# Overlap of the latent-query normalisation statistic with the first query up-projection tiles, and an earlier start for each rope-rotation matmul

A Trainium2 kernel in raw Bass, reviewed for correctness before it was run.

## The reference

~~~python
import math
import jax, jax.numpy as jnp
from jax import lax
import numpy as np
D_MODEL = 1024
BATCH = 1
SEQ = 512
DEPTH = 2
DEC_BATCH = 8
DEC_SEQ = 4
PAST_LEN = 4096
PAGE_SIZE = 128
N_A_LAYERS = DEPTH // 2
N_B_LAYERS = DEPTH - N_A_LAYERS
GLA_HEADS = 4
GLA_DK = (D_MODEL // 2) // GLA_HEADS
GLA_DV = D_MODEL // GLA_HEADS
GLA_GATE_RANK = 16
GLA_GATE_TEMP = 16.0
GLA_CHUNK = 64
MLA_HEADS = 8
MLA_NOPE = 128
MLA_ROPE = 64
MLA_V = 128
MLA_Q_RANK = 384
MLA_KV_RANK = 256
ROPE_THETA = 10000.0
Q_BLOCK = 128
FFN_DIM = 2816
CONV_W = 3
EPS = 1e-6
kernel_name = 'yoco_gla_mla_convffn_step'
def rmsnorm(x, g):
    xf = x.astype(jnp.float32)
    y = xf * lax.rsqrt(jnp.mean(xf * xf, axis=-1, keepdims=True) + EPS)
    return (y * g.astype(jnp.float32)).astype(x.dtype)
def rope(x, pos):
    half = x.shape[-1] // 2
    inv = ROPE_THETA ** (-jnp.arange(half, dtype=jnp.float32) / half)
    ang = pos.astype(jnp.float32)[:, None] * inv[None, :]
    ang = ang.reshape((ang.shape[0],) + (1,) * (x.ndim - 3) + (half,))
    cos, sin = jnp.cos(ang), jnp.sin(ang)
    xf = x.astype(jnp.float32)
    x1, x2 = xf[..., :half], xf[..., half:]
    return jnp.concatenate([x1 * cos - x2 * sin, x2 * cos + x1 * sin], axis=-1).astype(x.dtype)
def gla_recurrence(q, k, v, lg, s0):
    B, T, H, _ = q.shape
    C = math.gcd(T, GLA_CHUNK)
    N = T // C
    def to_chunks(a):
        return a.reshape(B, N, C, H, a.shape[-1]).transpose(1, 0, 3, 2, 4).astype(jnp.float32)
    tril = jnp.tril(jnp.ones((C, C), dtype=bool))
    def step(S, inp):
        qc, kc, vc, gc = inp
        b = jnp.cumsum(gc, axis=2)
        b_last = b[:, :, -1:, :]
        qe = qc * jnp.exp(b)
        ke = kc * jnp.exp(-b)
        A = jnp.where(tril, jnp.einsum('bhtk,bhsk->bhts', qe, ke), 0.0)
        o = jnp.einsum('bhts,bhsv->bhtv', A, vc) + jnp.einsum('bhtk,bhkv->bhtv', qe, S)
        S_new = jnp.swapaxes(jnp.exp(b_last), -1, -2) * S + jnp.einsum(
            'bhsk,bhsv->bhkv', kc * jnp.exp(b_last - b), vc)
        return S_new, o
    S, o = lax.scan(step, s0.astype(jnp.float32), (to_chunks(q), to_chunks(k), to_chunks(v), to_chunks(lg)))
    o = o.transpose(1, 0, 3, 2, 4).reshape(B, T, H, v.shape[-1])
    return o.astype(v.dtype), S
def gla_mixer(h, s0, w_q, w_k, w_v, w_gk1, w_gk2, b_gk, w_r, g_norm, w_o):
    B, T, _ = h.shape
    q = (h @ w_q).reshape(B, T, GLA_HEADS, GLA_DK) * (GLA_DK ** -0.5)
    k = (h @ w_k).reshape(B, T, GLA_HEADS, GLA_DK)
    v = (h @ w_v).reshape(B, T, GLA_HEADS, GLA_DV)
    lg = jax.nn.log_sigmoid(((h @ w_gk1) @ w_gk2 + b_gk).astype(jnp.float32)) / GLA_GATE_TEMP
    lg = lg.reshape(B, T, GLA_HEADS, GLA_DK)
    o, s_new = gla_recurrence(q, k, v, lg, s0)
    o = rmsnorm(o, g_norm) * jax.nn.silu((h @ w_r).reshape(B, T, GLA_HEADS, GLA_DV))
    return o.reshape(B, T, GLA_HEADS * GLA_DV) @ w_o, s_new
def mla_attend(q_abs, q_rope, ckv, kr, q_pos, k_pos):
    B, T, H, R = q_abs.shape
    qb = math.gcd(T, Q_BLOCK)
    nb = T // qb
    scale = (MLA_NOPE + MLA_ROPE) ** -0.5
    def blocks(a):
        return jnp.moveaxis(a.reshape((B, nb, qb) + a.shape[2:]), 1, 0)
    def one_block(args):
        qa, qr, qp = args
        s = (jnp.einsum('bqhr,bkr->bhqk', qa, ckv) + jnp.einsum('bqhd,bkd->bhqk', qr, kr)).astype(jnp.float32) * scale
        s = jnp.where((k_pos[None, :] <= qp[:, None])[None, None], s, -jnp.inf)
        pr = jax.nn.softmax(s, axis=-1).astype(ckv.dtype)
        return jnp.einsum('bhqk,bkr->bqhr', pr, ckv)
    o = lax.map(one_block, (blocks(q_abs), blocks(q_rope), q_pos.reshape(nb, qb)))
    return jnp.moveaxis(o, 0, 1).reshape(B, T, H, R)
def mla_mixer(h, q_pos, k_pos, ckv_all, kr_all, w_dq, q_norm, w_uq, w_uk, w_uv, w_o):
    B, T, _ = h.shape
    cq = rmsnorm(h @ w_dq, q_norm)
    q = (cq @ w_uq).reshape(B, T, MLA_HEADS, MLA_NOPE + MLA_ROPE)
    q_nope = q[..., :MLA_NOPE]
    q_rope = rope(q[..., MLA_NOPE:], q_pos)
    q_abs = jnp.einsum('bthn,rhn->bthr', q_nope, w_uk)
    o_lat = mla_attend(q_abs, q_rope, ckv_all, kr_all, q_pos, k_pos)
    o = jnp.einsum('bthr,rhv->bthv', o_lat, w_uv).reshape(B, T, MLA_HEADS * MLA_V)
    return o @ w_o
def conv_ffn(h, buf, w_gate, w_up, conv_w, conv_b, w_down):
    T = h.shape[1]
    u = h @ w_gate
    upad = jnp.concatenate([buf.astype(u.dtype), u], axis=1)
    c = conv_b + sum(conv_w[j] * upad[:, j:j + T] for j in range(CONV_W))
    y = (jax.nn.gelu(c) * (h @ w_up)) @ w_down
    return y, upad[:, -(CONV_W - 1):]
def trunk(x, gla_s0, conv_s0, past_ckv, past_kr, p):
    B, T, _ = x.shape
    n_past = past_ckv.shape[1]
    q_pos = n_past + jnp.arange(T, dtype=jnp.int32)
    k_pos = jnp.arange(n_past + T, dtype=jnp.int32)
    gla_states, conv_bufs = [], []
    ckv_new = kr_new = ckv_all = kr_all = None
    for l in range(DEPTH):
        h = rmsnorm(x, p['norm_mix_pre'][l])
        if l < N_A_LAYERS:
            mix, s_new = gla_mixer(h, gla_s0[l], p['gla_w_q'][l], p['gla_w_k'][l], p['gla_w_v'][l],
                                   p['gla_w_gk1'][l], p['gla_w_gk2'][l], p['gla_b_gk'][l],
                                   p['gla_w_r'][l], p['gla_norm'][l], p['gla_w_o'][l])
            gla_states.append(s_new)
        else:
            if l == N_A_LAYERS:
                hk = rmsnorm(x, p['mla_kv_src_norm'])
                ckv_new = rmsnorm(hk @ p['mla_w_dkv'], p['mla_kv_norm'])
                kr_new = rope(hk @ p['mla_w_kr'], q_pos)
                ckv_all = jnp.concatenate([past_ckv.astype(ckv_new.dtype), ckv_new], axis=1)
                kr_all = jnp.concatenate([past_kr.astype(kr_new.dtype), kr_new], axis=1)
            j = l - N_A_LAYERS
            mix = mla_mixer(h, q_pos, k_pos, ckv_all, kr_all, p['mla_w_dq'][j], p['mla_q_norm'][j],
                            p['mla_w_uq'][j], p['mla_w_uk'], p['mla_w_uv'], p['mla_w_o'][j])
        x = x + rmsnorm(mix, p['norm_mix_post'][l])
        h = rmsnorm(x, p['norm_ffn_pre'][l])
        f, buf = conv_ffn(h, conv_s0[l], p['ffn_w_gate'][l], p['ffn_w_up'][l], p['ffn_conv_w'][l],
                          p['ffn_conv_b'][l], p['ffn_w_down'][l])
        conv_bufs.append(buf)
        x = x + rmsnorm(f, p['norm_ffn_post'][l])
    return x, jnp.stack(gla_states), jnp.stack(conv_bufs), ckv_new, kr_new
def setup_inputs(seed: int = 0) -> dict:
    key = jax.random.key(seed)
    ks = iter(jax.random.split(key, 48))
    f32 = jnp.float32
    def nrm(shape, fan_in):
        return jax.random.normal(next(ks), shape, f32) * (fan_in ** -0.5)
    def gain(shape):
        return 1.0 + 0.05 * jax.random.normal(next(ks), shape, f32)
    n_pages = PAST_LEN // PAGE_SIZE
    n_used = DEC_BATCH * n_pages
    n_pool = n_used + max(1, n_used // 4)
    D, F = D_MODEL, FFN_DIM
    out = {}
    out['x_prompt'] = jax.random.normal(next(ks), (BATCH, SEQ, D), f32)
    out['x_sample'] = jax.random.normal(next(ks), (DEC_BATCH, DEC_SEQ, D), f32)
    out['state_gla'] = 0.5 * jax.random.normal(next(ks), (N_A_LAYERS, DEC_BATCH, GLA_HEADS, GLA_DK, GLA_DV), f32)
    out['state_ffn_conv'] = jax.random.normal(next(ks), (DEPTH, DEC_BATCH, CONV_W - 1, F), f32)
    out['cache_ckv'] = jax.random.normal(next(ks), (n_pool, PAGE_SIZE, MLA_KV_RANK), f32)
    out['cache_krope'] = jax.random.normal(next(ks), (n_pool, PAGE_SIZE, MLA_ROPE), f32)
    out['page_table'] = jax.random.permutation(next(ks), n_pool)[:n_used].reshape(DEC_BATCH, n_pages).astype(jnp.int32)
    out['norm_mix_pre'] = gain((DEPTH, D))
    out['norm_mix_post'] = gain((DEPTH, D))
    out['norm_ffn_pre'] = gain((DEPTH, D))
    out['norm_ffn_post'] = gain((DEPTH, D))
    out['ffn_w_gate'] = nrm((DEPTH, D, F), D)
    out['ffn_w_up'] = nrm((DEPTH, D, F), D)
    out['ffn_conv_w'] = nrm((DEPTH, CONV_W, F), CONV_W)
    out['ffn_conv_b'] = 0.02 * jax.random.normal(next(ks), (DEPTH, F), f32)
    out['ffn_w_down'] = nrm((DEPTH, F, D), F)
    A = N_A_LAYERS
    out['gla_w_q'] = nrm((A, D, GLA_HEADS * GLA_DK), D)
    out['gla_w_k'] = nrm((A, D, GLA_HEADS * GLA_DK), D)
    out['gla_w_v'] = nrm((A, D, GLA_HEADS * GLA_DV), D)
    out['gla_w_gk1'] = nrm((A, D, GLA_GATE_RANK), D)
    out['gla_w_gk2'] = nrm((A, GLA_GATE_RANK, GLA_HEADS * GLA_DK), GLA_GATE_RANK)
    out['gla_b_gk'] = 0.1 * jax.random.normal(next(ks), (A, GLA_HEADS * GLA_DK), f32)
    out['gla_w_r'] = nrm((A, D, GLA_HEADS * GLA_DV), D)
    out['gla_norm'] = gain((A, GLA_DV))
    out['gla_w_o'] = nrm((A, GLA_HEADS * GLA_DV, D), GLA_HEADS * GLA_DV)
    Bn = N_B_LAYERS
    out['mla_kv_src_norm'] = gain((D,))
    out['mla_w_dkv'] = nrm((D, MLA_KV_RANK), D)
    out['mla_kv_norm'] = gain((MLA_KV_RANK,))
    out['mla_w_kr'] = nrm((D, MLA_ROPE), D)
    out['mla_w_uk'] = nrm((MLA_KV_RANK, MLA_HEADS, MLA_NOPE), MLA_KV_RANK)
    out['mla_w_uv'] = nrm((MLA_KV_RANK, MLA_HEADS, MLA_V), MLA_KV_RANK)
    out['mla_w_dq'] = nrm((Bn, D, MLA_Q_RANK), D)
    out['mla_q_norm'] = gain((Bn, MLA_Q_RANK))
    out['mla_w_uq'] = nrm((Bn, MLA_Q_RANK, MLA_HEADS * (MLA_NOPE + MLA_ROPE)), MLA_Q_RANK)
    out['mla_w_o'] = nrm((Bn, MLA_HEADS * MLA_V, D), MLA_HEADS * MLA_V)
    return out
def reference(x_prompt, x_sample, state_gla, state_ffn_conv, cache_ckv, cache_krope, page_table,
              norm_mix_pre, norm_mix_post, norm_ffn_pre, norm_ffn_post,
              ffn_w_gate, ffn_w_up, ffn_conv_w, ffn_conv_b, ffn_w_down,
              gla_w_q, gla_w_k, gla_w_v, gla_w_gk1, gla_w_gk2, gla_b_gk, gla_w_r, gla_norm, gla_w_o,
              mla_kv_src_norm, mla_w_dkv, mla_kv_norm, mla_w_kr, mla_w_uk, mla_w_uv,
              mla_w_dq, mla_q_norm, mla_w_uq, mla_w_o):
    p = dict(norm_mix_pre=norm_mix_pre, norm_mix_post=norm_mix_post, norm_ffn_pre=norm_ffn_pre,
             norm_ffn_post=norm_ffn_post, ffn_w_gate=ffn_w_gate, ffn_w_up=ffn_w_up, ffn_conv_w=ffn_conv_w,
             ffn_conv_b=ffn_conv_b, ffn_w_down=ffn_w_down, gla_w_q=gla_w_q, gla_w_k=gla_w_k, gla_w_v=gla_w_v,
             gla_w_gk1=gla_w_gk1, gla_w_gk2=gla_w_gk2, gla_b_gk=gla_b_gk, gla_w_r=gla_w_r, gla_norm=gla_norm,
             gla_w_o=gla_w_o, mla_kv_src_norm=mla_kv_src_norm, mla_w_dkv=mla_w_dkv, mla_kv_norm=mla_kv_norm,
             mla_w_kr=mla_w_kr, mla_w_uk=mla_w_uk, mla_w_uv=mla_w_uv, mla_w_dq=mla_w_dq, mla_q_norm=mla_q_norm,
             mla_w_uq=mla_w_uq, mla_w_o=mla_w_o)
    bp = x_prompt.shape[0]
    gla0_p = jnp.zeros((N_A_LAYERS, bp, GLA_HEADS, GLA_DK, GLA_DV), jnp.float32)
    conv0_p = jnp.zeros((DEPTH, bp, CONV_W - 1, FFN_DIM), x_prompt.dtype)
    ckv0_p = jnp.zeros((bp, 0, MLA_KV_RANK), x_prompt.dtype)
    kr0_p = jnp.zeros((bp, 0, MLA_ROPE), x_prompt.dtype)
    y_prompt, gla_p, conv_p, ckv_p, kr_p = trunk(x_prompt, gla0_p, conv0_p, ckv0_p, kr0_p, p)
    bd = x_sample.shape[0]
    past_ckv = cache_ckv[page_table].reshape(bd, -1, MLA_KV_RANK)
    past_kr = cache_krope[page_table].reshape(bd, -1, MLA_ROPE)
    y_sample, gla_s, conv_s, ckv_s, kr_s = trunk(x_sample, state_gla, state_ffn_conv, past_ckv, past_kr, p)
    return (y_prompt, y_sample, gla_p, gla_s, conv_p, conv_s, ckv_p, ckv_s, kr_p, kr_s)
_drawn_inputs = setup_inputs
def setup_inputs(seed=0):
    import zlib
    import numpy as np
    out = dict(_drawn_inputs(seed))
    spreads = {}
    factors = {'ffn_conv_b': 3.292}
    for name, (base, spread) in spreads.items():
        noise = np.random.default_rng([zlib.crc32(name.encode()), seed]).standard_normal(out[name].shape)
        drawn = base * np.exp(spread * noise) if base else spread * noise
        out[name] = __import__('jax').numpy.asarray(drawn.astype(out[name].dtype))
    for name, factor in factors.items():
        out[name] = (out[name] * factor).astype(out[name].dtype)
    return out
~~~

## The kernel before

This version passed the check below.

Parts that the change does not touch are left out, as marked.

~~~python
import numpy as np
import concourse.bass as bass
from concourse import mybir
from contextlib import ExitStack
F32 = mybir.dt.float32
F32R = mybir.dt.float32r
U32 = mybir.dt.uint32
I32 = mybir.dt.int32
ALU = mybir.AluOpType
ACT = mybir.ActivationFunctionType
AX = mybir.AxisListType
P = 128
D = 1024
DC = D // P
SEQ, NSEQ, TS = 512, 8, 4
NS = NSEQ * TS
NT = SEQ + NS
HALF = NT // 2
DEPTH = 2
H_G, DK, DV = 4, 128, 256
CH = 64
NCH = SEQ // CH
TILES = SEQ // P
RANK = 16
GATE_TEMP = 16.0
H_M, NOPE, ROPE, VD = 8, 128, 64, 128
QR, KVR = 384, 256
QC, KC = QR // P, KVR // P
FF = 2816
FC = FF // P
PAST, PAGE = 4096, 128
NPG = PAST // PAGE
ROW = KVR + ROPE
EPS = 1e-6
SCALE = (NOPE + ROPE) ** -0.5
NEG = -1e30
SLOT = FC // 2 * P
GROUP = 4 * 4 * ROW
PCOL = {}
# ... lines 40 to 45 left out
NPAR = _n
PLAIN = 4
PAIRS = FC - PLAIN
GATE_UP = 2 * PLAIN + PAIRS
DIRECT = 2
# ... lines 51 to 54 left out
PRODUCTS = 7
# ... lines 56 to 63 left out
SQ_BASE = [0, 8, 16, 24, 32, 40, 42, 45, 53, 61]
SQ_LEN = [8, 8, 8, 8, 8, 2, 3, 8, 8, 8]
# ... lines 66 to 81 left out
def trunk_program(nc, io):
    ctx = ExitStack()
    with ctx:
        def sem(name):
            return ctx.enter_context(nc.semaphore(name))
# ... lines 87 to 117 left out
        Z = A0 + 34816
        GU = 3 * CH
        GW = TILES * GU + NS
# ... lines 121 to 130 left out
        GT = Z + 80768
# ... lines 132 to 140 left out
        S = at("S", GT + 8192, [P, H_G, DV])
# ... lines 142 to 156 left out
        E = Z + 95744
        US = 2 + SEQ
        UW = US + NSEQ * (2 + TS)
        CW = UW - 2
# ... lines 161 to 228 left out
        lin = ctx.enter_context(nc.psum_tensor("lin", [P, 4, 512], F32))
        px = ctx.enter_context(nc.psum_tensor("px", [P, 4, 512], F32))
# ... lines 231 to 272 left out
        OPS = 1 + PRODUCTS + FC
        US_ALL = 3 * PLAIN + 5 * PAIRS
# ... lines 275 to 297 left out
        NU = TILES * H_G
# ... lines 299 to 304 left out
        LAG_O = 5
        UNIT_AT = {gla_slot(u): u for u in range(NU)}
        SK_AT = {14 * h + 3: h for h in range(H_G)}
        SQ_AT = {14 * h + 4: h for h in range(H_G)}
        SO_AT = {14 * h + 7: h for h in range(H_G)}
        SD_AT = {14 * h + 9 + 2 * g: (h, g) for h in range(H_G) for g in range(NSEQ // 2)}
        LAST_TURN, SAMPLE_SUM = 56, 51
        SILU_AT, GATE_AT = {54: (0, 1, 2), 55: (3, 4, 5), 57: (6,)}, {55: (0, 1), 56: (2, 3), 57: (4, 5), 58: (6,)}
        GATE_STEPS = 11
# ... lines 314 to 346 left out
        UNITS = 2 * NSEQ
# ... lines 348 to 371 left out
        BY_PAIR = (2, 4, 8)
        FIRST_ORDER = (0, 1, 2, 5, 3, 6, 7, 4)
        SECOND_ORDER = (0, 5, 1, 6, 2, 7, 3, 4)
        POOL_1ST, POOL_2ND = DC - 3, DC - 3
        LAG = 4
# ... lines 377 to 383 left out
        HALVED = (1, 3, 7, 9)
        AHEAD = {1: 4, 3: 4, 7: 4}
# ... lines 386 to 393 left out
        EARLY = 4
        LAG_D = FC // 2
        last_t = sum(AHEAD.values())
        SECOND_STEP = {0: 0, 1: 1, 5: 2, 2: 3, 6: 4, 3: 5, 7: 6, 4: 7}
# ... lines 398 to 406 left out
        def _(sp_):
# ... lines 408 to 433 left out
            load_run(io["w8"], 2, 2, 10)
            sp_.wait_ge(sq_used, SQ_LEN[0])
            sp_.dma_start(St[0][:], io["state"][0]).then_inc(st_in[0], 16)
            load_run(io["w8"], 12, 12, 2)
# ... lines 438 to 519 left out
            sp_.dma_start(io["ckv"], ckf[:]).then_inc(y_out, 16)
            sp_.wait_ge(rot_done, 3)
            sp_.dma_start(io["krope"], krf[0:ROPE, :]).then_inc(y_out, 16)
            load_run(io["w8"], P_UK, s8 + 6, 4)
# ... lines 524 to 548 left out
        def _(pool):
            g = nc.gpsimd
            def split_lo(p):
# ... lines 552 to 555 left out
                g.tensor_tensor(w_l[:, p % 2, 0:n], raw_panel(p)[:, 0:n], w_h[:, p % 2, 0:n].bitcast(F32), ALU.subtract).then_inc(w_lo, 1)
            def split_lo_at(i, step_, p, chunks):
                pool.wait_ge(w_hi, i * step_ + hi_parts(p + 1))
                n = P * chunks
# ... lines 560 to 625 left out
            for p in range(P_M1 + 2, P_M3):
                split_lo(p)
                if p == P_UK:
                    pool.wait_ge(sq_used, SQ_BASE[7])
                    pool.wait_ge(stat_ps, sums_before(7))
                    pool.wait_ge(ck_norm, KC)
                    pool.wait_ge(rot_done, 3)
                    pool.wait_ge(w_lo, lo_parts(P_UK + 1))
                    for half in range(2):
# ... lines 635 to 651 left out
        def _(act):
            fn = nc.scalar.activation
            def split_hi(p, cols=None):
# ... lines 655 to 660 left out
                fn(w_h[:, p % 2, 0:n], raw_panel(p)[:, 0:n], ACT.Copy).then_inc(w_hi, 1)
            def split_hi_at(i, step, p, chunks):
                act.wait_ge(raw_ready[p % 2], i * (8 * step) + 16 * (p // 2 + 1))
                act.wait_ge(w_used, i * step + used(p - 1))
# ... lines 665 to 668 left out
            def square(i, src):
                if i >= 2:
                    act.wait_ge(sq_used, i - 1)
                fn(sq[:, i % 2, :], src, ACT.Square).then_inc(sq_done, 1)
            def log_exp_table():
                nc.scalar.preload_act_table_set("natural_log_exp_and_others")
            def rstd(n, width, out, too=None):
                if n in BY_PAIR:
                    act.wait_ge(stat_ps, sums_before(n) + 4)
                else:
                    act.wait_ge(sq_used, SQ_BASE[n] + SQ_LEN[n])
                fn(out[:], px[:, 0:2, 0:HALF], ACT.Ln, scale=1.0 / width, bias=col("eps")).then_inc(stat_ln, 1)
                act.wait_ge(stat_ln, n + 1)
# ... lines 682 to 685 left out
            def last_squares(n, t, gain, also=None):
                i = SQ_BASE[n] + SQ_LEN[n] - 1
                act.wait_ge(sq_used, i - 1)
                act.wait_ge(h_tile, first_halves(n) + 1)
                fn(sq[:, i % 2, first], lin[:, 2 * (t % 2), 0:HALF], ACT.Square).then_inc(h_sq, 1)
# ... lines 691 to 702 left out
                fn(sq[:, i % 2, second], lin[:, 2 * (t % 2) + 1, 0:HALF], ACT.Square).then_inc(sq_done, 1)
                act.wait_ge(sq_used, i + 1)
                fn(rstd_y[:, 1, :], px[:, 1, 0:HALF], ACT.Ln, scale=1.0 / D, bias=col("eps")).then_inc(stat_ln, 1)
                act.wait_ge(stat_ln, n + 1)
                fn(rstd_p[:, 1, :], rstd_y[:, 1, :], ACT.Exp, scale=-0.5).then_inc(rstd_done, 1)
            def last_two_squares(n, t, gain):
                i = SQ_BASE[n] + SQ_LEN[n] - 1
                for m in range(2):
                    act.wait_ge(sq_used, i - 2 + m)
                    act.wait_ge(h_tile, first_halves(n) + m + 1)
                    fn(sq[:, (i - 1 + m) % 2, first], lin[:, 2 * ((t + m) % 2), 0:HALF], ACT.Square).then_inc(h_sq, 1)
# ... lines 714 to 717 left out
                for m in range(2):
# ... lines 719 to 721 left out
                    for ch in range(AHEAD[n]) if m == 0 else ():
                        act.wait_ge(h_x, ahead_before(n) + ch + 1)
                        fn(direct_x[n][:, ch, first], x[:, ch, first], ACT.Copy, scale=col(gain[0], gain[1] + ch)).then_inc(h_f, 1)
                act.wait_ge(sq_used, i + 1)
                fn(rstd_y[:, 1, :], px[:, 1, 0:HALF], ACT.Ln, scale=1.0 / D, bias=col("eps")).then_inc(stat_ln, 1)
                act.wait_ge(stat_ln, n + 1)
# ... lines 728 to 858 left out
            def ffn(layer, pa, ta, pb, tb_, n_stat):
# ... lines 860 to 1024 left out
                with act.Fori(0, DC // 2 - 1) as i:
                    for m in (1, 2):
                        for k in range(2):
                            split_hi_at(i, 4, pb + 2 * m + k + 2, 11)
                        act.wait_ge(evac, i * 2 + (tb_ + m + 1))
                        act.wait_ge(sq_used, i * 2 + (i0 + m - 1))
                        fn(sq[:, (i0 + m) % 2, :], y_ffn[:, i * 2 + m, :], ACT.Square).then_inc(sq_done, 1)
                last_squares(n_stat + 1, tb_ + DC - 1, None if layer else ("kv_src", 0), also=pb + 2 * DC)
# ... lines 1033 to 1050 left out
            for k in range(QC):
                act.wait_ge(evac, T_M1 + 4 + k)
                square(SQ_BASE[6] + k, cq[:, k, :])
                fn(cq_h[:, k, :], cq[:, k, :], ACT.Copy, scale=col("q_norm", k)).then_inc(cqh_done, 1)
            split_hi(P_UQ + 1)
            rstd(6, QR, rstd_q)
# ... lines 1057 to 1064 left out
            NM = H_M * TILES
# ... lines 1066 to 1145 left out
        def _(dve):
# ... lines 1147 to 1159 left out
            def add_square(i, first, n):
                dve.wait_ge(sq_done, i + 1)
                if first:
                    if sums_before(n):
                        dve.wait_ge(stat_ps, sums_before(n))
                    v.tensor_copy(flat(ssq[:]), sq[:, i % 2, :]).then_inc(sq_used, 1)
                else:
                    dve.wait_ge(sq_used, i)
                    v.tensor_tensor(flat(ssq[:]), flat(ssq[:]), sq[:, i % 2, :], ALU.add).then_inc(sq_used, 1)
            def split_x_lo(h_, l_, ch, gain, n, tok=slice(0, NT)):
                dve.wait_ge(xh_done, n)
# ... lines 1171 to 1349 left out
            def output_tiles(t0, n, y_gain):
                for m in range(DC):
                    if m >= DC - 2:
                        half_input(n, y_mix, y_gain, (2 * (m - DC + 2),))
                        dve.wait_ge(sq_done, SQ_BASE[n] + m + 1)
                    leave(t0 + m, y_mix[:, m, :])
                    if m < DC - 2:
                        add_square(SQ_BASE[n] + m, m == 0, n)
            def next_input(event, n, t_last, y, y_gain, i0):
# ... lines 1359 to 1363 left out
                for ch in range(DC):
# ... lines 1365 to 1367 left out
                    if ch % 2:
                        i, m = i0 + ch, ch // 2
                        dve.wait_ge(sq_done, i + 1)
                        dve.wait_ge(stat_ps, sums_before(n + 1) + max(m - 1, 0))
                        v.tensor_tensor(pair_sum[m % 2], sq[:, (i - 1) % 2, :], sq[:, i % 2, :], ALU.add).then_inc(sq_used, 2)
            def ffn(layer, pa, ta, pb, tb_, n_stat):
                f0, us0, ps_, ts_ = layer * FC, layer * US_ALL, pa + 2 * PLAIN, ta + 2 * PLAIN
# ... lines 1375 to 1594 left out
                up_first(None, j)
                for k in range(4, FC // 2):
                    operand_lo(k)
                conv(None, j)
                product(None, j)
                for k in range(FC // 2, FC):
                    operand_lo(k)
                i0 = SQ_BASE[n_stat + 1]
                def tile(i, m, squares=True):
                    dve.wait_ge(w_used, used(pb + (2 * m + 2 if m else 3)) if i is None else i * 4 + used(pb + 2 * m + 2))
                    out = y_ffn[:, m, :] if i is None else y_ffn[:, i * 2 + m, :]
                    v.tensor_copy(halves(out) if i is None else y_ffn[:, i * 2 + m, :].rearrange("p (a b) -> p a b", a=2),
                                  lin2(tb_ + m)).then_inc(evac, 1)
                    if not squares:
                        return
                    dve.wait_ge(sq_done, i0 + m + 1 if i is None else i * 2 + (i0 + m + 1))
                    if i is None and m == 0:
                        dve.wait_ge(stat_ps, sums_before(n_stat + 1))
                        v.tensor_copy(flat(ssq[:]), sq[:, (i0 + m) % 2, :]).then_inc(sq_used, 1)
                    else:
                        dve.wait_ge(sq_used, i0 + m if i is None else i * 2 + (i0 + m))
                        v.tensor_tensor(flat(ssq[:]), flat(ssq[:]), sq[:, (i0 + m) % 2, :], ALU.add).then_inc(sq_used, 1)
                tile(None, 0)
                with dve.Fori(0, DC // 2 - 1) as i:
                    for m in (1, 2):
                        tile(i, m)
                if layer == 0:
                    half_input(3, y_ffn, ("ffn_post", 0), range(0, AHEAD[3], 2))
                    dve.wait_ge(sq_done, i0 + DC)
                    tile(None, DC - 1, squares=False)
            output_tiles(T_G2, 1, ("mix_post", 0))
            next_input(0, 1, T_F0A, y_mix, ("mix_post", 0), SQ_BASE[2])
            ffn(0, P_F0A - DIRECT, T_F0A, P_F0B, T_F0B, 2)
            next_input(1, 3, T_M1, y_ffn, ("ffn_post", 0), SQ_BASE[4])
            def rotate(n, dst):
                dve.wait_ge(rot_ps, n + 1)
                v.tensor_tensor(halves(rot[:, 0, :]), px[:, 2:4, 0:HALF], halves(sin[:]), ALU.mult).then_inc(rot_done, 1)
                v.tensor_tensor(rot[:, 1, :], dst, cos[:], ALU.mult).then_inc(rot_done, 1)
                dve.wait_ge(rot_done, 3 * n + 2)
                v.tensor_tensor(dst, rot[:, 0, :], rot[:, 1, :], ALU.add).then_inc(rot_done, 1)
            for ch in range(DC):
                if ch == 1:
                    leave(T_M1, ckf[:, 0, :])
                    leave(T_M1 + 1, ckf[:, 1, :])
                if ch in (2, 3):
                    r = ch - 2
                    dve.wait_ge(rstd_done, 5)
                    dve.wait_ge(evac, T_M1 + r + 1)
                    v.tensor_tensor(ckf[:, r, :], ckf[:, r, :], flat(rstd_x[:]), ALU.mult).then_inc(scaled, 1)
                split_x_lo(xs_h, xs_l, ch, col("mix_pre", DC + ch), 4 * DC + ch + 1)
            leave(T_M1 + 2, krf[:], rstd_x)
            for r in range(KC):
                if r < KC - 1:
                    add_square(SQ_BASE[5] + r, r == 0, 5)
            leave(T_M1 + 3, cq[:, 0, :], rstd_x)
            dve.wait_ge(rstd_done, 6)
            for r in range(KC):
                v.scalar_tensor_tensor(out=ckf[:, r, :], in0=ckf[:, r, :], scalar=col("kv_norm", r), in1=flat(rstd_y[:]),
                                       op0=ALU.mult, op1=ALU.mult).then_inc(ck_norm, 1)
            for r in range(KC):
                dve.wait_ge(ckh_done, r + 1)
                dve.wait_ge(ck_norm, r + 1)
                v.tensor_tensor(ck_l[:, r, :], ckf[:, r, 0:SEQ], ck_h[:, r, :].bitcast(F32), ALU.subtract).then_inc(ckl_done, 1)
            dve.wait_ge(mla_in, 16 * 9)
            rotate(0, krf[:])
            for k in range(QC):
                if k:
                    leave(T_M1 + 3 + k, cq[:, k, :], rstd_x)
                if k < QC - 1:
                    add_square(SQ_BASE[6] + k, k == 0, 6)
                dve.wait_ge(cqh_done, k + 1)
                v.scalar_tensor_tensor(out=cq_l[:, k, :], in0=cq[:, k, :], scalar=col("q_norm", k), in1=cq_h[:, k, :].bitcast(F32),
                                       op0=ALU.mult, op1=ALU.subtract).then_inc(cql_done, 1)
            dve.wait_ge(rstd_done, 7)
            for t in range(12):
                leave(T_UQ + t, q[:, t, :], rstd_q)
            for n in range(4):
                dve.wait_ge(evac, T_UQ + 9 + n)
                rotate(1 + n, q[:, 8 + n, :])
                for h in (2 * n, 2 * n + 1):
# ... lines 1675 to 1681 left out
            NM = H_M * TILES
# ... lines 1683 to 1702 left out
            def sample_queries():
                dve.wait_ge(w_used, used(P_M3))
                dve.wait_ge(qa_ps, 2)
                dve.wait_ge(rot_done, 15)
                for r in range(KC):
                    v.tensor_copy(qabs[:, r].rearrange("p b (h t) -> p h b t", t=TS),
# ... lines 1709 to 1813 left out
            for ch in range(POOL_1ST, DC):
                dve.wait_ge(h_t, last_t + ch + 1)
                add_last(ch, 0).then_inc(xv_done, 1)
            dve.wait_ge(sq_done, SQ_BASE[9] + DC)
            last_copy(1).then_inc(evac, 1)
            dve.wait_ge(rstd_done, 10)
# ... lines 1820 to 1828 left out
        def _(pe):
            mm = nc.tensor.matmul
            def take_panel(p):
                pe.wait_ge(w_lo, lo_parts(p + 1))
            def free_set(t):
                if not isinstance(t, int) or t >= 2:
                    pe.wait_ge(evac, t - 1)
            def tile_matmuls(slot, out_set, x_h, x_l, chunks, w0=0, start=True, stop=True, halves_=(0, 1)):
                n = len(chunks)
                for k, ch in enumerate(chunks):
                    for m, (w, v) in enumerate(((w_h, x_h), (w_h, x_l), (w_l, x_h))):
                        for half in halves_:
                            last = mm(lin[:, 2 * out_set + half, 0:HALF], w[:, slot, (w0 + k) * P:(w0 + k + 1) * P],
                                      (v[ch] if isinstance(v, list) else v[:, ch, :])[:, half * HALF:(half + 1) * HALF],
                                      start=start and k == 0 and m == 0, stop=stop and k == n - 1 and m == 2)
                return last
            def panel(p, t, x_h, x_l, arrive=None):
                take_panel(p)
                free_set(t)
                if arrive is not None:
                    pe.wait_ge(xl_done, arrive + DC)
                tile_matmuls(p % 2, t % 2, x_h, x_l, range(DC)).then_inc(w_used, 1)
            def last_two_tiles(p, t, n):
                i = SQ_BASE[n] + SQ_LEN[n] - 1
                part = lambda m, half, lo, hi: tile_matmuls((p + m) % 2, (t + m) % 2, xg_h, xg_l, range(lo, hi), w0=lo, start=lo == 0,
                                                            stop=hi == DC, halves_=(half,))
                take_panel(p)
                free_set(t)
                part(0, 0, 0, DC).then_inc(h_tile, 1)
                take_panel(p + 1)
                free_set(t + 1)
                part(1, 0, 0, 4)
                pe.wait_ge(sq_used, i - 1)
                pe.wait_ge(stat_ln, n)
                ones_matmuls(flat(ssq[:]), True, False).then_inc(stat_ps, 1)
# ... lines 1864 to 1872 left out
                pe.wait_ge(sq_done, i)
                mm(px[:, 1, 0:HALF], ones[:], sq[:, (i - 1) % 2, second], start=False, stop=False).then_inc(sq_used, 1)
                part(1, 1, 4, DC).then_inc(w_used, 1)
            def last_sum(n):
                i = SQ_BASE[n] + SQ_LEN[n] - 1
                pe.wait_ge(sq_done, i + 1)
                mm(px[:, 1, 0:HALF], ones[:], sq[:, i % 2, second], start=False, stop=True).then_inc(sq_used, 1)
            def last_down_tile(p, t, n, low, high):
                i = SQ_BASE[n] + SQ_LEN[n] - 1
                part = lambda slot, chunks, w0, half, start, stop: tile_matmuls(slot % 2, t % 2, a_hs, a_l, chunks, w0=w0, start=start, stop=stop, halves_=(half,))
                part(p, low, 0, 0, True, False)
                part(p, low[:EARLY], 0, 1, True, False)
                take_panel(p + 1)
                part(p + 1, high[:-1], 0, 0, False, False)
                pe.wait_ge(sq_used, i)
                pe.wait_ge(stat_ln, n)
                ones_matmuls(flat(ssq[:]), True, False).then_inc(stat_ps, 1)
# ... lines 1890 to 1900 left out
            def direct_tiles(t, n, before):
                w, x_ = direct_w[n], direct_x[n]
                pe.wait_ge(direct_in[n], 32)
                free_set(t)
                for k in range(AHEAD[n]):
                    pe.wait_ge(h_f, ahead_before(n) + k + 1)
                    direct_chunk(t, w[:, 0, :], x_, k, (0,))
                    if k == 1:
                        last_sum(n)
                free_set(t + 1)
                for k in range(AHEAD[n]):
                    direct_chunk(t + 1, w[:, 1, :], x_, k, (0,))
                for k in range(DC):
                    pe.wait_ge(xh_done, before + k + 1)
                    if k == DC - 1:
                        pair_squares(n + 1, k)
                    for m in range(DIRECT):
                        last = direct_chunk(t + m, w[:, m, :], x_, k, (1,) if k < AHEAD[n] else (0, 1))
                        if k == DC - 1:
                            last.then_inc(tile_done, 1)
                    if k % 2 and k < DC - 1:
                        pair_squares(n + 1, k)
            def first_panels(p, t, arrive, n):
                take_panel(p)
                free_set(t)
                for k in range(DC + LAG):
                    if k < DC:
                        part = dict(w0=k, start=k == 0, stop=k == DC - 1)
                        pe.wait_ge(xl_done, arrive + k + 1)
                        last = tile_matmuls(p % 2, t % 2, xg_h, xg_l, (k,), **part)
                        if k == DC - 1:
                            last.then_inc(w_used, 1)
                    if k == DC:
                        stat(n)
                    if k == LAG:
                        take_panel(p + 1)
                        free_set(t + 1)
                    if k >= LAG:
                        j = k - LAG
                        last = tile_matmuls((p + 1) % 2, (t + 1) % 2, xg_h, xg_l, (j,), w0=j, start=j == 0, stop=j == DC - 1)
                last.then_inc(w_used, 1)
            def ones_matmuls(src, start, stop):
                for half in range(2):
                    last = mm(px[:, half, 0:HALF], ones[:], src[:, half * HALF:(half + 1) * HALF], start=start, stop=stop)
                return last
            def pair_squares(n, k):
                if k == 1:
                    pe.wait_ge(stat_ln, n)
                pe.wait_ge(sq_used, SQ_BASE[n] + k + 1)
                ones_matmuls(pair_sum[k // 2 % 2], k == 1, k == SQ_LEN[n] - 1).then_inc(stat_ps, 1)
            def stat(n):
                last = SQ_BASE[n] + SQ_LEN[n] - 1
                pe.wait_ge(sq_used, last)
                if n:
                    pe.wait_ge(stat_ln, n)
                ones_matmuls(flat(ssq[:]), True, False).then_inc(stat_ps, 1)
                pe.wait_ge(sq_done, last + 1)
                ones_matmuls(sq[:, last % 2, :], False, True).then_inc(sq_used, 1)
            def values_by_token(n):
                pe.wait_ge(evac, 10 + n)
                if n == 0:
                    pe.wait_ge(gla_in, 112)
                else:
                    pe.wait_ge(vt_free, 2 * n)
                for i in range(TILES):
                    nc.tensor.transpose(px[:, 0, i * P:(i + 1) * P], vr[:, (9 + n) % 2, i * P:(i + 1) * P], ident[:])
                nc.tensor.transpose(px[:, 1, 0:P], vr[:, (9 + n) % 2, NT - P:NT], ident[:]).then_inc(vt_ps, 1)
            pe.wait_ge(cst, 32)
            for p in range(R0):
                if p == 0:
                    first_panels(0, 0, 0, 0)
                elif p > 1:
                    panel(p, p, xg_h, xg_l)
                if p in (1, 3, 5, 7):
                    h = (p - 1) // 2
                    if h == 0:
                        pe.wait_ge(evac, 1)
                        pe.wait_ge(gla_in, 112)
                    pe.wait_ge(z_free, h)
                    for half in range(2):
                        last = mm(px[:, 2 + half, 0:HALF], wgk2[:, h * DK:(h + 1) * DK],
                                  g_gk[:, half * HALF:(half + 1) * HALF], start=True, stop=True)
                    last.then_inc(z_ps, 1)
                if p >= 10:
                    values_by_token(p - 10)
            pe.wait_ge(mz, 2)
            pe.wait_ge(qkd, GATE_STEPS * H_G)
            def intra(n):
                i, h, tok = unit(n)
                c0 = i * GU
                if n:
                    pe.wait_ge(am_done, n)
                    pe.wait_ge(kdt_done, n)
                mm(k_bank_g[:, 0:CH], g_k[:, h, c0:c0 + P], g_q[:, h, c0 + CH:c0 + P], start=True, stop=True)
                mm(k_bank_g[:, CH:P], g_k[:, h, c0 + CH:c0 + GU], g_q[:, h, c0:c0 + CH], start=True, stop=True)
# ... lines 1996 to 2066 left out
            for s in range(DC * DC):
                p, c_ = R0 + s // DC, s % DC
                if c_ == 0:
                    take_panel(p)
                    free_set(p)
                if s == 1:
# ... lines 2073 to 2096 left out
                elif p == P_G2 - 1:
                    last.then_inc(xg_free, 1)
            take_panel(P_G2)
            free_set(T_G2)
            for k in range(DC + LAG_O):
                if k < DC:
                    pe.wait_ge(ol_done, k + 1)
                    last = tile_matmuls(P_G2 % 2, T_G2 % 2, xg_h, xg_l, (k,), w0=k, start=k == 0, stop=k == DC - 1)
                    if k == DC - 1:
                        last.then_inc(w_used, 1)
                if k == LAG_O:
                    take_panel(P_G2 + 1)
                    free_set(T_G2 + 1)
                if k >= LAG_O:
                    j = k - LAG_O
                    last = tile_matmuls((P_G2 + 1) % 2, (T_G2 + 1) % 2, xg_h, xg_l, (j,), w0=j, start=j == 0, stop=j == DC - 1)
            last.then_inc(w_used, 1)
            for k in range(2, DC - 2):
                panel(P_G2 + k, T_G2 + k, xg_h, xg_l)
            last_two_tiles(P_F0A - 2, T_F0A - 2, 1)
            def ffn(layer, pa, ta, pb, tb_, n_stat):
                ps_, ts_, ops0, parts0, outs0 = pa + 2 * PLAIN, ta + 2 * PLAIN, layer * (PRODUCTS + FC), 4 * PAIRS * layer, 2 * PAIRS * layer
                direct_tiles(ta, n_stat - 1, 5 * DC if layer else DC)
                take_panel(pa + 2)
                free_set(ta + 2)
                for k in range(DC):
                    pe.wait_ge(xl_done, (3 if layer else 1) * DC + k + 1)
                    last = tile_matmuls((pa + 2) % 2, (ta + 2) % 2, xg_h, xg_l, (k,), w0=k, start=k == 0, stop=k == DC - 1)
                last.then_inc(w_used, 1)
                for m in range(3, 2 * PLAIN):
# ... lines 2127 to 2165 left out
                down = lambda k: range(k * FC // 2, (k + 1) * FC // 2)
                take_panel(pb)
                free_set(tb_)
                pe.wait_ge(u_out, outs0 + 2 * PAIRS - 1)
                for ch in range(FC // 2 + LAG_D):
                    if ch == LAG_D:
                        take_panel(pb + 1)
                        free_set(tb_ + 1)
                    if ch >= LAG_D:
                        last = tile_matmuls((pb + 1) % 2, (tb_ + 1) % 2, a_hs, a_l, (ch - LAG_D,), w0=ch - LAG_D, start=ch == LAG_D, stop=False)
                        if ch == FC // 2 + LAG_D - 1:
                            last.then_inc(w_used, 1)
                    if ch < FC // 2:
                        pe.wait_ge(op_l, ops0 + PRODUCTS + ch + 1)
                        last = tile_matmuls(pb % 2, tb_ % 2, a_hs, a_l, (ch,), w0=ch, start=ch == 0, stop=False)
                        if ch == FC // 2 - 1:
                            last.then_inc(w_used, 1)
                for m in range(2):
                    take_panel(pb + 2 + m)
                    for ch in down(1):
                        pe.wait_ge(op_l, ops0 + PRODUCTS + ch + 1)
                        last = tile_matmuls((pb + m) % 2, (tb_ + m) % 2, a_hs, a_l, (ch,), w0=ch - FC // 2, start=False, stop=ch == FC - 1)
                    last.then_inc(w_used, 1)
                def whole_tile(i, m):
                    for k in range(2):
                        pe.wait_ge(w_lo, lo_parts(pb + 2 * m + k + 1) if i is None else i * 4 + lo_parts(pb + 2 * m + k + 1))
                        if k == 0:
                            pe.wait_ge(evac, tb_ + m - 1 if i is None else i * 2 + (tb_ + m - 1))
                        tile_matmuls((pb + k) % 2, (tb_ + m) % 2, a_hs, a_l, down(k), start=k == 0, stop=k == 1).then_inc(w_used, 1)
                with pe.Fori(0, 2) as i:
                    for m in (2, 3):
                        whole_tile(i, m)
                whole_tile(None, 6)
                m = DC - 1
                take_panel(pb + 2 * m)
                free_set(tb_ + m)
                last_down_tile(pb + 2 * m, tb_ + m, n_stat + 1, down(0), down(1))
                if layer:
                    last_sum(n_stat + 1)
            ffn(0, P_F0A - DIRECT, T_F0A, P_F0B, T_F0B, 2)
            def rotate(n, src):
                if n:
                    pe.wait_ge(rot_done, 3 * n)
                for half in range(2):
                    last = mm(px[:, 2 + half, 0:HALF], swap[:], src[:, half * HALF:(half + 1) * HALF], start=True, stop=True)
                last.then_inc(rot_ps, 1)
            direct_tiles(T_M1, 3, 3 * DC)
            pe.wait_ge(raw_ready[P_M1 % 2], 16 * (P_M1 // 2 + 1))
            free_set(T_M1 + 2)
            for k in range(DC):
                last = direct_chunk(T_M1 + 2, w_raw[:, P_M1 % 2, :], xf_a, k)
            last.then_inc(w_used, 1)
            panel(P_M1 + 1, T_M1 + 3, xs_h, xs_l, arrive=16)
            stat(5)
            pe.wait_ge(mla_in, 16 * 9)
            pe.wait_ge(evac, T_M1 + 3)
            rotate(0, krf)
            panel(P_M1 + 2, T_M1 + 4, xs_h, xs_l)
            panel(P_M1 + 3, T_M1 + 5, xs_h, xs_l)
            stat(6)
            pe.wait_ge(cql_done, QC)
            for k in range(4):
                take_panel(P_UQ + k)
                for j in range(3):
                    t = T_UQ + 3 * k + j
                    free_set(t)
                    tile_matmuls((P_UQ + k) % 2, t % 2, cq_h, cq_l, range(QC), w0=j * QC).then_inc(w_used if j == 2 else tile_done, 1)
            def rotate_query(n):
                pe.wait_ge(evac, T_UQ + 9 + n)
                rotate(1 + n, q[:, 8 + n, :])
            rotate_query(0)
            pe.wait_ge(sq_used, SQ_BASE[7])
            pe.wait_ge(stat_ln, 7)
            for g in range(H_M // 4):
                for j in range(4):
                    last = mm(px[32 * j:32 * j + 32, 0, g * KVR:(g + 1) * KVR], q[:, 4 * g + j, SEQ:NT], wukt[:, 4 * g + j, :],
                              start=True, stop=True, tile_position=(0, 32 * j))
            last.then_inc(qa_ps, 1)
            pe.wait_ge(ck_norm, KC)
            for r in range(KC):
                last = nc.tensor.transpose(px[0:NS, 1, r * P:(r + 1) * P], ckf[:, r, SEQ:NT], ident[:])
            last.then_inc(ckn_ps, 1)
            pe.wait_ge(ckl_done, KC)
            for k in range(2):
                take_panel(P_UK + k)
                for j in range(4):
                    t = T_UK + 4 * k + j
                    free_set(t)
                    for r in range(KC):
                        for m, (w, v) in enumerate(((w_h, ck_h), (w_h, ck_l), (w_l, ck_h))):
                            last = mm(lin[:, 2 * (t % 2), :], w[:, (P_UK + k) % 2, (j * KC + r) * P:(j * KC + r + 1) * P], v[:, r, :],
                                      start=r == 0 and m == 0, stop=r == KC - 1 and m == 2)
                    last.then_inc(w_used if j == 3 else tile_done, 1)
                    if (k, j) == (0, 1):
                        pe.wait_ge(qa_out, 1)
                        for g in range(H_M // 4):
                            for r in range(KC):
                                last = nc.tensor.transpose(px[:, 0, r * KVR + g * P:r * KVR + (g + 1) * P],
                                                           flat(tb[:])[:, g * KVR + r * P:g * KVR + (r + 1) * P], ident[:])
                        last.then_inc(qa_ps, 1)
                    if j % 2 and 4 * k + j < 6:
                        rotate_query((4 * k + j + 1) // 2)
            for k in range(2):
                take_panel(P_UV + k)
                for j in range(4):
                    t = T_UV + 4 * k + j
                    free_set(t)
                    for r in range(KC):
                        for m, (v, w) in enumerate(((ck_h, w_h), (ck_l, w_h), (ck_h, w_l))):
                            last = mm(lin[:, 2 * (t % 2), :], v[:, r, j * P:(j + 1) * P], w[:, (P_UV + k) % 2, r * 512:(r + 1) * 512],
                                      start=r == 0 and m == 0, stop=r == KC - 1 and m == 2)
                    last.then_inc(w_used if j == 3 else tile_done, 1)
            NM = H_M * TILES
            tr_bank = (banks[3], banks[4])
            pv_bank = (banks[5], banks[6])
            pe.wait_ge(evac, T_UV)
            pe.wait_ge(rot_done, 15)
            def scores(n):
                h, qb = divmod(n, TILES)
# ... lines 2285 to 2405 left out
            page_values(UNITS - 1)
            def first_half(p, t, chunks):
                tile_matmuls(p % 2, t % 2, xg_h, xg_l, chunks, w0=chunks[0], start=chunks[0] == 0, stop=chunks[-1] == DC - 1,
                             halves_=(0,))
# ... lines 2410 to 2448 left out
            for k in range(2):
                tile_matmuls((P_M3 + k) % 2, (T_M3 + k) % 2, xg_h, xg_l, range(DC), halves_=(1,)).then_inc(w_used, 1)
            for k in range(2, DC - 2):
                panel(P_M3 + k, T_M3 + k, xg_h, xg_l)
            last_two_tiles(P_F1A - 2, T_F1A - 2, 7)
            ffn(1, P_F1A - DIRECT, T_F1A, P_F1B, T_F1B, 8)
_OUTS = [("y_t", (P, DC, NT)), ("gla_p", (P, H_G, DV)), ("gla_s", (H_G, P, NSEQ, DV)),
# ... lines 2456 to 2462 left out
def laid_out(inp):
# ... lines 2464 to 2532 left out
    out["cos"] = np.ascontiguousarray(np.tile(np.cos(ang).astype(f32).T, (4, 1)))
    out["sin"] = np.ascontiguousarray(np.tile(np.sin(ang).astype(f32).T, (4, 1)))
# ... lines 2535 to 2544 left out
def kernel(**inputs):
# ... lines 2546 to 2550 left out
    for name, arr in arrays.items():
        io[name] = nc.dram_tensor(name, arr.shape, mybir.dt.from_np(arr.dtype), kind="ExternalInput").ap()
    for name, shape in _OUTS:
        io[name] = nc.dram_tensor(name, shape, F32, kind="ExternalOutput").ap()
# ... lines 2555 to 2569 left out
~~~

## The change

The tensor engine should stop idling while the last squares of the latent query `cq` are produced and summed. The statistic for norm 6 is split into `stat_sum` and `stat_last`, and chunk-wise parts of the first two `P_UQ` tiles are issued as soon as their `cq_l` chunks exist. The rope rotations are also loosened. The tensor engine may refill `px[:, 2:4]` once the vector engine's first product has read it, and the vector engine guards its own `rot` scratch with an explicit wait.

~~~diff
--- before.py
+++ after.py
@@ -1627,8 +1627,10 @@
             ffn(0, P_F0A - DIRECT, T_F0A, P_F0B, T_F0B, 2)
             next_input(1, 3, T_M1, y_ffn, ("ffn_post", 0), SQ_BASE[4])
             def rotate(n, dst):
                 dve.wait_ge(rot_ps, n + 1)
+                if n:
+                    dve.wait_ge(rot_done, 3 * n)
                 v.tensor_tensor(halves(rot[:, 0, :]), px[:, 2:4, 0:HALF], halves(sin[:]), ALU.mult).then_inc(rot_done, 1)
                 v.tensor_tensor(rot[:, 1, :], dst, cos[:], ALU.mult).then_inc(rot_done, 1)
                 dve.wait_ge(rot_done, 3 * n + 2)
                 v.tensor_tensor(dst, rot[:, 0, :], rot[:, 1, :], ALU.add).then_inc(rot_done, 1)
@@ -1947,16 +1949,20 @@
                 if k == 1:
                     pe.wait_ge(stat_ln, n)
                 pe.wait_ge(sq_used, SQ_BASE[n] + k + 1)
                 ones_matmuls(pair_sum[k // 2 % 2], k == 1, k == SQ_LEN[n] - 1).then_inc(stat_ps, 1)
-            def stat(n):
-                last = SQ_BASE[n] + SQ_LEN[n] - 1
-                pe.wait_ge(sq_used, last)
+            def stat_sum(n):
+                pe.wait_ge(sq_used, SQ_BASE[n] + SQ_LEN[n] - 1)
                 if n:
                     pe.wait_ge(stat_ln, n)
                 ones_matmuls(flat(ssq[:]), True, False).then_inc(stat_ps, 1)
+            def stat_last(n):
+                last = SQ_BASE[n] + SQ_LEN[n] - 1
                 pe.wait_ge(sq_done, last + 1)
                 ones_matmuls(sq[:, last % 2, :], False, True).then_inc(sq_used, 1)
+            def stat(n):
+                stat_sum(n)
+                stat_last(n)
             def values_by_token(n):
                 pe.wait_ge(evac, 10 + n)
                 if n == 0:
                     pe.wait_ge(gla_in, 112)
@@ -2204,9 +2210,9 @@
                     last_sum(n_stat + 1)
             ffn(0, P_F0A - DIRECT, T_F0A, P_F0B, T_F0B, 2)
             def rotate(n, src):
                 if n:
-                    pe.wait_ge(rot_done, 3 * n)
+                    pe.wait_ge(rot_done, 3 * n - 2)
                 for half in range(2):
                     last = mm(px[:, 2 + half, 0:HALF], swap[:], src[:, half * HALF:(half + 1) * HALF], start=True, stop=True)
                 last.then_inc(rot_ps, 1)
             direct_tiles(T_M1, 3, 3 * DC)
@@ -2221,16 +2227,31 @@
             pe.wait_ge(evac, T_M1 + 3)
             rotate(0, krf)
             panel(P_M1 + 2, T_M1 + 4, xs_h, xs_l)
             panel(P_M1 + 3, T_M1 + 5, xs_h, xs_l)
-            stat(6)
+            def query_part(k, j, chunks):
+                t = T_UQ + 3 * k + j
+                if chunks[0] == 0:
+                    free_set(t)
+                last = tile_matmuls((P_UQ + k) % 2, t % 2, cq_h, cq_l, chunks, w0=j * QC + chunks[0], start=chunks[0] == 0, stop=chunks[-1] == QC - 1)
+                if chunks[-1] == QC - 1:
+                    last.then_inc(w_used if j == 2 else tile_done, 1)
+            take_panel(P_UQ)
+            pe.wait_ge(cql_done, 1)
+            query_part(0, 0, (0,))
+            stat_sum(6)
+            pe.wait_ge(cql_done, 2)
+            query_part(0, 0, (1,))
+            stat_last(6)
+            query_part(0, 1, (0, 1))
             pe.wait_ge(cql_done, QC)
-            for k in range(4):
+            query_part(0, 0, (2,))
+            query_part(0, 1, (2,))
+            query_part(0, 2, range(QC))
+            for k in range(1, 4):
                 take_panel(P_UQ + k)
                 for j in range(3):
-                    t = T_UQ + 3 * k + j
-                    free_set(t)
-                    tile_matmuls((P_UQ + k) % 2, t % 2, cq_h, cq_l, range(QC), w0=j * QC).then_inc(w_used if j == 2 else tile_done, 1)
+                    query_part(k, j, range(QC))
             def rotate_query(n):
                 pe.wait_ge(evac, T_UQ + 9 + n)
                 rotate(1 + n, q[:, 8 + n, :])
             rotate_query(0)
~~~

## The check

The check is the build for the chip, then a run in the instruction-level simulator with its race detector on. The run must end, and the outputs must be finite and agree with the reference within bounds. The ways it can end:

A. it passes
B. a data race: two accesses to the same memory (SBUF, PSUM or DRAM) that nothing orders, a PSUM bank conflict among them
C. a semaphore race: a wait that different increments can meet, or an increment or clear that is not ordered with a wait and can change what the wait sees
D. deadlock or hang: instructions wait on each other for ever, whether the build finds the cycle, the simulator stops, or the run times out
E. NaN or inf turns up in an output or on the way
F. wrong values: finite, but they differ from the reference by more than the check allows
G. a read of memory that was never written or still holds another tile's data, or an access out of bounds
H. the build refuses the kernel: no space, an operand or instruction that the hardware rules do not allow, or a check of the builder such as low-precision accumulation
I. the chip stops the program with an error

## The review, before the run

**Rotation PSUM, `px[:, 2:4]`.** This is the riskiest edit. The tensor engine writes it, and only the first vector product in `rotate` reads it. Rotation n-1 raises `rot_done` to 3n-2, 3n-1 and 3n.
- The new wait `pe.wait_ge(rot_done, 3 * n - 2)` is met by the increment of rotation n-1's first product, the last reader of those banks. For n = 1..4 the values are 1, 4, 7 and 10.
- All increments shown come from the in-order vector engine, so no other increment can meet the wait early.

**Scratch `rot`.** The old wait of 3n on the tensor engine also stopped the vector engine from overwriting `rot[:, 0]` and `rot[:, 1]` before the previous add had read them. That protection is replaced by `dve.wait_ge(rot_done, 3 * n)` ahead of both products. The wait refers only to earlier vector work, so it cannot hang.

**What else the looser wait gives up.** The tensor engine no longer knows that the second product and the add of rotation n-1 are finished.
- The rotation source is an unrotated tile, `q[:, 8 + n, :]`, guarded by `evac >= T_UQ + 9 + n`.
- Rotated data is read after `rot_done >= 15`, or after `rot_done >= 3` for `krf`. The visible consumers (scores, `sample_queries`, SP, Pool) carry those waits themselves.

**Statistic 6.** `SQ_BASE[6]` is 42 and its length is 3.
- `stat_sum(6)` waits `sq_used >= 44`, reached after the vector adds of squares 42 and 43, and `stat_ln >= 6`.
- `stat_last(6)` waits `sq_done >= 45` and raises `sq_used` to 45.
- These are the old values in the old order. `stat(n)` calls both halves, so other callers are unchanged.

**Deadlock over the new order.**
- `take_panel(P_UQ)` now precedes the statistic. The scalar engine does `split_hi(P_UQ + 1)` after its `cq` loop, so panel `P_UQ` is split before that loop in panel order. Its slot was last used by `P_M1 + 2`, which the tensor engine has already finished.
- `cql_done >= 1` needs square 42, `cq_h[:, 0]` and the earlier vector work. None of that waits on later tensor work.
- `free_set(T_UQ)` needs `evac >= T_M1 + 5`, the vector engine's k = 1 `leave`. `free_set(T_UQ + 1)` needs `T_M1 + 6`, its k = 2 `leave`. Both depend only on panels already run.
- Square 44 needs `sq_used >= 43` and `evac >= T_M1 + 6`, so `stat_last` can finish.
- The third tile needs `evac >= T_UQ + 1`, hence `rstd(6)`. Its inputs, `sq_used` 45 and the split of `P_UQ + 1`, come earlier.

**Operand chunks.** `cql_done` 1 and 2 cover chunks 0 and 1. Tile 1's `(0, 1)` part runs after the wait of 2, and every chunk-2 part follows `cql_done >= QC`. Each `cq_l` chunk waited on `cqh_done`, so `cq_h` is ordered through it. Later writes go to other chunks.

**Accumulation groups.** Tile 0 and the statistic are open together, and after the statistic closes, two `lin` tiles are. They use separate banks: `2 * out_set + half` in `lin`, and `px[:, 0:2]`. By the Trainium skill's "PSUM — Partial Sum Buffer" page, a starting matmul clears written-bits only within its own bank, so no group disturbs another. `start` is set only when `chunks[0] == 0`, and `stop` only when `chunks[-1] == QC - 1`.

**Indices and counts.** `w0 = j * QC + chunks[0]` gives 0, 1, 2 for tile 0 and 3, 5 for tile 1, whose `(0, 1)` part takes 3 and 4. `range(QC)` supports both index forms. Tile 0 and tile 1 still raise `tile_done` in order, then tile 2 raises `w_used`, so `leave` sees the same counts.

**Numerics.** The per-bank order over chunks and hi/lo terms is unchanged, so the sums are the same.

**Least trusted place.** The reduced rotation wait deserves the least trust, because an omitted consumer could have relied on the tensor engine having seen the previous add. No visible line does, and the final wait of 15 was always needed for rotation 4.

A 93%, B 3%, C 1%, D 1%, E 0.3%, F 0.7%, G 0.3%, H 0.5%, I 0.2%.

Forecast: A

## The result

The version passed the check. It also gave the right result on a Trainium2 chip.

## An earlier try

An earlier version of this change failed with a data race:

~~~text
RaceCondition: Single-core race (core 0)
WRITE(rot_165) without proper synchronization with prior op READ(rot_165) which is DVE instruction #708, but this WRITE is only synchronized with DVE instructions through #707.
Prior Instruction I-8706 : DVE TensorTensor wait:S[rot_done]>=5 out=[dt.float32@q_146_set+4352:[[6528, 128], [1, 544]]] in=[dt.float32@rot_165_set:[[1088, 128], [1, 544]], dt.float32@rot_165_set+544:[[1088, 128], [1, 544]]] op=AluOpType.add  update:S[rot_done]++1
Current Instruction I-8713 : DVE TensorTensor wait:S[rot_ps]>=3 out=[dt.float32@rot_165_set:[[1088, 128], [1, 544]]] in=[dt.float32@px_set+1024:[[2048, 128], [512, 2], [1, 272]], dt.float32@sin_161_set:[[544, 128], [1, 544]]] op=AluOpType.mult  update:S[rot_done]++1
~~~

From that version to this one:

~~~diff
--- before.py
+++ after.py
@@ -1622,18 +1622,20 @@
                     half_input(3, y_ffn, ("ffn_post", 0), range(0, AHEAD[3], 2))
                     dve.wait_ge(sq_done, i0 + DC)
                     tile(None, DC - 1, squares=False)
             output_tiles(T_G2, 1, ("mix_post", 0))
             next_input(0, 1, T_F0A, y_mix, ("mix_post", 0), SQ_BASE[2])
             ffn(0, P_F0A - DIRECT, T_F0A, P_F0B, T_F0B, 2)
             next_input(1, 3, T_M1, y_ffn, ("ffn_post", 0), SQ_BASE[4])
             def rotate(n, dst):
                 dve.wait_ge(rot_ps, n + 1)
+                if n:
+                    dve.wait_ge(rot_done, 3 * n)
                 v.tensor_tensor(halves(rot[:, 0, :]), px[:, 2:4, 0:HALF], halves(sin[:]), ALU.mult).then_inc(rot_done, 1)
                 v.tensor_tensor(rot[:, 1, :], dst, cos[:], ALU.mult).then_inc(rot_done, 1)
                 dve.wait_ge(rot_done, 3 * n + 2)
                 v.tensor_tensor(dst, rot[:, 0, :], rot[:, 1, :], ALU.add).then_inc(rot_done, 1)
             for ch in range(DC):
                 if ch == 1:
                     leave(T_M1, ckf[:, 0, :])
                     leave(T_M1 + 1, ckf[:, 1, :])
                 if ch in (2, 3):
~~~

## Which parts matter

Each of these was run through the same check:

- the change without its part at lines 2208 to 2208 (from `pe.wait_ge(rot_done, 3 * n)`) of the kernel before: passed the check
- the change without its part at lines 2225 to 2232 (from `stat(6)`) of the kernel before: passed the check

## Why

**Rotation scratch `rot`.** This is where the change could have failed, and an earlier try did fail here. That try differed only in lacking the two lines `if n:` / `dve.wait_ge(rot_done, 3 * n)`.

The tool named an add with `wait:S[rot_done]>=5` and a later product with `wait:S[rot_ps]>=3`. From `3 * n + 2` = 5 the add belongs to rotation 1, and from `n + 1` = 3 the product belongs to rotation 2. The product writes `rot[:, 0, :]` while the add may still be reading it.

Before the change the order went through the tensor engine:
- Its rotation 2 waited for `rot_done` 6, which rotation 1's add raises.
- Only then did it raise `rot_ps` to 3.

With `3 * n - 2` it waits for 4, which rotation 1's first product raises. The vector engine's own wait for 5 covers the second product but not the add. That agrees with "only synchronized with DVE instructions through #707", where the add is #708.

The new vector wait for `3 * n` = 6 covers the add. The prior increments come to exactly 6, and all come from earlier vector instructions, so the wait can always be met. It stands before both products, so `rot[:, 1, :]` is covered too.

Program order on one engine was not accepted as an order. The Trainium skill's "VectorE: DVE Perf Modes" page gives a related warning: the drain after each operation does not make a same-engine read-after-write safe.

**Rotation PSUM, `px[:, 2:4]`.** Rotation n-1's first product is the only reader in `rotate`, and it raises `rot_done` to 3n - 2. The tensor engine waits for that value before it refills the banks, and the product waits on `rot_ps` before it reads. A wait one lower would not itself cover that read (not run).

**The two rotation edits together.** With the tensor engine's old `3 * n` and the new vector wait, the check still passed. The vector wait is then redundant but harmless. It is needed once the tensor engine waits for less.

**Statistic 6 and the first query tiles.** `stat_sum(6)` waits for `sq_used` 44 and `stat_ln` 6. `stat_last(6)` waits for `sq_done` 45 and raises `sq_used` to 45. These are the values and the order of the old `stat(6)`.

Each query part follows the count that covers its chunks:
- Chunk 0 of tile 0 follows `cql_done` 1.
- Chunk 1 of tile 0, and tile 1's `(0, 1)`, follow 2.
- Every use of chunk 2 follows `QC`.

`w0=j * QC + chunks[0]` keeps the weight columns, and `start` and `stop` still fall on the first and last chunk. The open sums lie in separate banks: `lin[:, 2 * out_set + half, ...]` for the tiles and `px[:, 0:2]` for the statistic. A `start` in one cannot clear the others.

No cycle arises. The third `leave` of `cq` and the last square depend on panels the tensor engine has already run. Had `(2,)` been issued ahead of `cql_done >= QC`, it would have read an operand not yet ordered (not run). The version without this reordering also passed, so correctness does not rest on it.

**Not settled.** No run shows the time saved. No run isolates the individual chunk waits.

## On a chip

This version also gave the right result on a Trainium2 chip, and one open point is whether other timings could expose an ordering that neither run met. Whether the earlier try's unordered overwrite of `rot` would spoil values on a chip was not run; the skill's VectorE page reports stale same-engine reads after writes, but the reverse case, a write after a read, rests on nothing shown.

## The review in hindsight

The forecast was right. The deciding step was the paragraph on `rot`: it saw that the tensor engine's old wait for `3n` "also stopped the vector engine from overwriting" the scratch, and that the new `dve.wait_ge(rot_done, 3 * n)` replaces that protection. The earlier try, which lacked exactly that wait, failed with the race this paragraph describes.

The review also counted `3 * n - 2` to the first product, the last reader of `px[:, 2:4]`, and matched the statistic's 44 and 45 to the old values. The two runs with one part left out passed, so the rest of the change stands without either of those parts. No real flaw shows.

The review placed its least trust in the reduced rotation wait, since an omitted consumer might have relied on the tensor engine having seen the previous add. No run with the new vector wait in place met one; what the earlier try met was the overwrite of `rot`.

## What to carry to other kernels

When a cross-engine wait is loosened, list everything the old value ordered, including buffers that the waiting engine never touches. Here the tensor engine's wait before refilling PSUM also ordered one rotation's vector add before the next rotation's products over a scratch tile, and a wait on the vector engine itself took over that order. Count which increment each wait value names, and do not take program order on the vector engine as an order for reused scratch; the race detector refused it.
